# Four-head value projection from 512-wide weight chunks, three-deep weight staging in half tiles, norm buffers moved into yT, and attention fillers rescheduled around the new chunk order

A Trainium2 kernel in Tile, reviewed for correctness before it was run.

## The reference

~~~python
import math
import jax, jax.numpy as jnp
from jax import lax
import numpy as np
D_MODEL = 1024
BATCH = 1
SEQ = 512
DEPTH = 2
EXPAND = 2
BRANCH = EXPAND * D_MODEL
N_HEADS = 16
QK_HALF = 64
V_DIM = 2 * QK_HALF
QK_WIDTH = N_HEADS * 2 * QK_HALF
N_MIXERS = 2
CHUNK = 128
SGU_GROUPS = 16
SGU_GROUP_DIM = BRANCH // SGU_GROUPS
N_BUCKETS = 32
MAX_DISTANCE = 128
Q_BLOCK = 128
EPS = 1e-6
N_ATTN = (DEPTH + 1) // 2
N_SGU = DEPTH // 2
kernel_name = "hybrid_diffattn_chunked_sgu"
def rms_norm(x, g):
    xf = x.astype(jnp.float32)
    y = xf * lax.rsqrt(jnp.mean(xf * xf, axis=-1, keepdims=True) + EPS)
    return (y * g.astype(jnp.float32)).astype(x.dtype)
def t5_bucket(rel):
    n = jnp.maximum(-rel, 0)
    max_exact = N_BUCKETS // 2
    nf = jnp.maximum(n, 1).astype(jnp.float32)
    large = max_exact + (jnp.log(nf / max_exact) / math.log(MAX_DISTANCE / max_exact)
                         * (N_BUCKETS - max_exact)).astype(jnp.int32)
    large = jnp.minimum(large, N_BUCKETS - 1)
    return jnp.where(n < max_exact, n, large)
def diff_attention_branch(h, w_in, lq1, lk1, lq2, lk2, subln_g, rel_bias, lam_init):
    B, S, _ = h.shape
    proj = h @ w_in
    q = proj[..., :QK_WIDTH].reshape(B, S, N_HEADS, 2, QK_HALF)
    k = proj[..., QK_WIDTH:2 * QK_WIDTH].reshape(B, S, N_HEADS, 2, QK_HALF)
    v = proj[..., 2 * QK_WIDTH:2 * QK_WIDTH + BRANCH].reshape(B, S, N_HEADS, V_DIM)
    gate = proj[..., 2 * QK_WIDTH + BRANCH:]
    lam = (jnp.exp(jnp.sum(lq1.astype(jnp.float32) * lk1.astype(jnp.float32)))
           - jnp.exp(jnp.sum(lq2.astype(jnp.float32) * lk2.astype(jnp.float32))) + lam_init)
    q = q.transpose(3, 0, 2, 1, 4)
    k = k.transpose(3, 0, 2, 1, 4)
    v = v.transpose(0, 2, 1, 3)
    k1, k2 = k[0], k[1]
    nb = S // Q_BLOCK
    qb = q.reshape(2, B, N_HEADS, nb, Q_BLOCK, QK_HALF).transpose(3, 0, 1, 2, 4, 5)
    k_pos = jnp.arange(S, dtype=jnp.int32)
    scale = QK_HALF ** -0.5
    table = rel_bias.astype(jnp.float32)
    def block(args):
        i, q_i = args
        q_pos = i * Q_BLOCK + jnp.arange(Q_BLOCK, dtype=jnp.int32)
        rel = k_pos[None, :] - q_pos[:, None]
        bias = table[t5_bucket(rel)].transpose(2, 0, 1)
        causal = rel <= 0
        def probs(qq, kk):
            s = jnp.einsum('bhqd,bhkd->bhqk', qq, kk).astype(jnp.float32) * scale + bias
            s = jnp.where(causal, s, -jnp.inf)
            return jax.nn.softmax(s, axis=-1)
        a = probs(q_i[0], k1) - lam * probs(q_i[1], k2)
        return jnp.einsum('bhqk,bhkd->bhqd', a.astype(v.dtype), v)
    o = lax.map(block, (jnp.arange(nb, dtype=jnp.int32), qb))
    o = o.transpose(1, 0, 3, 2, 4).reshape(B, S, N_HEADS, V_DIM)
    o = rms_norm(o, subln_g) * (1.0 - lam_init)
    o = o.reshape(B, S, BRANCH)
    return o * jax.nn.silu(gate)
def spatial_gating_branch(h, w_in, v_gain, w_s, b_s):
    B, S, _ = h.shape
    proj = h @ w_in
    u = proj[..., :BRANCH]
    v = rms_norm(proj[..., BRANCH:2 * BRANCH], v_gain)
    gate = proj[..., 2 * BRANCH:]
    v = v.reshape(B, S // CHUNK, CHUNK, SGU_GROUPS, SGU_GROUP_DIM)
    causal = jnp.tril(jnp.ones((CHUNK, CHUNK), dtype=bool))
    w = jnp.where(causal[None], w_s, jnp.zeros((), w_s.dtype))
    y = jnp.einsum('gts,bcsgd->bctgd', w, v) + b_s.T[:, :, None]
    y = y.reshape(B, S, BRANCH)
    return u * y * jax.nn.silu(gate)
def setup_inputs(seed: int = 0) -> dict:
    key = jax.random.key(seed)
    ks = jax.random.split(key, 17)
    f32 = jnp.float32
    n = lambda k, shape, s: jax.random.normal(k, shape, f32) * s
    return {
        "x": n(ks[0], (BATCH, SEQ, D_MODEL), 1.0),
        "rel_bias": n(ks[1], (N_BUCKETS, N_HEADS), 0.5),
        "attn_norm": 1.0 + n(ks[2], (N_ATTN, D_MODEL), 0.02),
        "attn_w_in": n(ks[3], (N_ATTN, D_MODEL, 2 * QK_WIDTH + 2 * BRANCH), D_MODEL ** -0.5),
        "attn_lam_q1": n(ks[4], (N_ATTN, QK_HALF), 0.1),
        "attn_lam_k1": n(ks[5], (N_ATTN, QK_HALF), 0.1),
        "attn_lam_q2": n(ks[6], (N_ATTN, QK_HALF), 0.1),
        "attn_lam_k2": n(ks[7], (N_ATTN, QK_HALF), 0.1),
        "attn_subln": 1.0 + n(ks[8], (N_ATTN, V_DIM), 0.02),
        "attn_w_out": n(ks[9], (N_ATTN, BRANCH, D_MODEL), BRANCH ** -0.5),
        "sgu_norm": 1.0 + n(ks[10], (N_SGU, D_MODEL), 0.02),
        "sgu_w_in": n(ks[11], (N_SGU, D_MODEL, 3 * BRANCH), D_MODEL ** -0.5),
        "sgu_v_norm": 1.0 + n(ks[12], (N_SGU, BRANCH), 0.02),
        "sgu_w_s": n(ks[13], (N_SGU, SGU_GROUPS, CHUNK, CHUNK), CHUNK ** -0.5),
        "sgu_b_s": 1.0 + n(ks[14], (N_SGU, SGU_GROUPS, CHUNK), 0.02),
        "sgu_w_out": n(ks[15], (N_SGU, BRANCH, D_MODEL), BRANCH ** -0.5),
        "final_norm": 1.0 + n(ks[16], (D_MODEL,), 0.02),
    }
def reference(x, rel_bias, attn_norm, attn_w_in, attn_lam_q1, attn_lam_k1, attn_lam_q2,
              attn_lam_k2, attn_subln, attn_w_out, sgu_norm, sgu_w_in, sgu_v_norm, sgu_w_s,
              sgu_b_s, sgu_w_out, final_norm):
    for i in range(DEPTH):
        j = i // N_MIXERS
        if i % N_MIXERS == 0:
            lam_init = 0.8 - 0.6 * math.exp(-0.3 * i)
            h = rms_norm(x, attn_norm[j])
            y = diff_attention_branch(h, attn_w_in[j], attn_lam_q1[j], attn_lam_k1[j],
                                      attn_lam_q2[j], attn_lam_k2[j], attn_subln[j],
                                      rel_bias, lam_init)
            x = x + y @ attn_w_out[j]
        else:
            h = rms_norm(x, sgu_norm[j])
            y = spatial_gating_branch(h, sgu_w_in[j], sgu_v_norm[j], sgu_w_s[j], sgu_b_s[j])
            x = x + y @ sgu_w_out[j]
    return rms_norm(x, final_norm)
_drawn_inputs = setup_inputs
def setup_inputs(seed=0):
    import zlib
    import numpy as np
    out = dict(_drawn_inputs(seed))
    spreads = {}
    factors = {'attn_lam_k1': 3.421,
     'attn_lam_q2': 3.625,
     'attn_subln': 5.257,
     'sgu_norm': 3.438,
     'sgu_v_norm': 8.0,
     'sgu_b_s': 6.214,
     'final_norm': 2.856}
    for name, (base, spread) in spreads.items():
        noise = np.random.default_rng([zlib.crc32(name.encode()), seed]).standard_normal(out[name].shape)
        drawn = base * np.exp(spread * noise) if base else spread * noise
        out[name] = __import__('jax').numpy.asarray(drawn.astype(out[name].dtype))
    for name, factor in factors.items():
        out[name] = (out[name] * factor).astype(out[name].dtype)
    return out
~~~

## The kernel before

This version passed the check below.

~~~python
import math
from contextlib import ExitStack
import numpy as np
import concourse.bass as bass
import concourse.tile as tile
from concourse import mybir
from concourse.masks import make_identity
F32 = mybir.dt.float32
F32R = mybir.dt.float32r
I32 = mybir.dt.int32
AF = mybir.ActivationFunctionType
ALU = mybir.AluOpType
P = 128
D = 1024
S = 512
BR = 2048
NH = 16
HALF = 64
NB = S // P
KD = D // P
KB = BR // P
NBUCK = 32
MAXD = 128
EPS = 1e-6
LAM_INIT = 0.8 - 0.6 * math.exp(0.0)
NEG = -3.0e38
TLEN = 640
def bucket_onehot():
    n = (S - 1) - np.arange(TLEN)
    nn = np.maximum(n, 0)
    half = NBUCK // 2
    nf = np.maximum(nn, 1).astype(np.float32)
    large = half + (
        np.log(nf / np.float32(half)) / np.float32(math.log(MAXD / half)) * np.float32(NBUCK - half)
    ).astype(np.int32)
    large = np.minimum(large, NBUCK - 1)
    b = np.where(nn < half, nn, large)
    b = np.where(n < 0, NBUCK, b)
    oh = np.zeros((NBUCK + 1, TLEN), np.float32)
    oh[b, np.arange(TLEN)] = 1.0
    return oh
def build(ctx, tc, x, rel_bias, attn_norm, w_in, lq1, lk1, lq2, lk2, subln, w_out,
          sgu_norm, sgu_w_in, sgu_v_norm, sgu_w_s, sgu_b_s, sgu_w_out, final_norm, onehot, out):
    nc = tc.nc
    def pool(name, bufs, **kw):
        return ctx.enter_context(tc.tile_pool(name=name, bufs=bufs, **kw))
    const = pool("const", 1)
    wraw = pool("wraw", 2)
    wsp = pool("wsp", 2)
    act = pool("act", 1)
    small = pool("small", 3)
    psum = pool("psum", 8, space=bass.MemoryType.PSUM)
    dram = pool("dram", 1, space=bass.MemoryType.DRAM)
    def bank(name):
        return psum.tile([P, S], F32, tag="ps", name=name)
    def in_src(w, n0):
        return w[0, :, n0:n0 + 2 * P].rearrange("(k p) n -> p k n", p=P), [KD, 2 * P]
    def wide_src(w, c, n0):
        return w[0, c * S:(c + 1) * S, n0:n0 + S].rearrange("(k p) n -> p k n", p=P), [4, S]
    chunks = []
    for p in range(NH // 2):
        for base in (2 * BR, 0, BR):
            chunks.append(in_src(w_in, base + p * 2 * P))
        if p == 0:
            for c in range(NH // 2):
                chunks.append(in_src(w_in, 3 * BR + c * 2 * P))
    for m in range(2):
        for c in range(4):
            chunks.append(wide_src(w_out, c, m * S))
    for c in range(2 * BR // S):
        chunks.append(wide_src(sgu_w_in, c % 2, BR + c // 2 * S))
    for c in range(NH // 2):
        for base in (2 * BR, 0):
            chunks.append(in_src(sgu_w_in, base + c * 2 * P))
    for m in range(2):
        for c in range(4):
            chunks.append(wide_src(sgu_w_out, c, m * S))
    raws, splits = {}, {}
    PIECES = 4
    def load(i):
        if i < len(chunks) and i not in raws:
            src, shape = chunks[i]
            raws[i] = wraw.tile([P] + shape, F32, tag="raw", name="raw")
            n = shape[0] // (2 if i == 0 else 1)
            for k in range(0, shape[0], n):
                nc.sync.dma_start(raws[i][:, k:k + n], src[:, k:k + n])
    def split(i, piece):
        if i >= len(chunks):
            return
        load(i)
        shape = chunks[i][1]
        if i not in splits:
            splits[i] = [wsp.tile([P] + shape, F32R, tag=t, name=t) for t in ("hi", "lo")] + [0]
        hi, lo, done = splits[i]
        if piece < done:
            return
        splits[i][2] = piece + 1
        n = shape[0] // PIECES
        sl = slice(piece * n, (piece + 1) * n)
        nc.scalar.copy(hi[:, sl], raws[i][:, sl])
        eng = nc.gpsimd if i < 2 else nc.vector
        eng.tensor_tensor(lo[:, sl], raws[i][:, sl], hi[:, sl].bitcast(F32), ALU.subtract)
    class Chunk:
        def __init__(self, i, n):
            for p in range(PIECES):
                split(i, p)
            load(i + 1)
            load(i + 2)
            self.i, self.n, self.t = i, n, 0
            self.hi, self.lo = splits[i][0], splits[i][1]
        def tick(self):
            self.t += 1
            for p in range(PIECES):
                if self.t >= self.n * (p + 1) // (PIECES + 1):
                    split(self.i + 1, p)
    xr = const.tile([P, NB, D], F32, name="xr")
    gb = const.tile([P, D], F32, name="gb")
    xv = x[0].rearrange("(b p) d -> p b d", p=P)
    nc.sync.dma_start(xr[:, 0, :], xv[:, 0, :])
    nc.sync.dma_start(gb, attn_norm.broadcast_to([P, D]))
    nc.sync.dma_start(xr[:, 1, :], xv[:, 1, :])
    load(0)
    for b in range(2, NB):
        nc.sync.dma_start(xr[:, b, :], xv[:, b, :])
    ident = const.tile([P, P], F32, name="ident")
    make_identity(nc, ident)
    flip = const.tile([P, P], F32, name="flip")
    nc.vector.tensor_copy(flip, ident[:, ::-1])
    MAGIC = 1597463007.0 - 2.0 ** 22 - 2.0 ** 30
    def newton(dst, v, n):
        y = small.tile([P, n], F32, name=f"ry{n}")
        u = small.tile([P, n], F32, name=f"ru{n}")
        nc.vector.tensor_scalar(y.bitcast(I32), v.bitcast(I32), -0.5, MAGIC, ALU.mult, ALU.add)
        for it in range(3):
            if n == 1:
                nc.vector.scalar_tensor_tensor(u, y, v, y, ALU.mult, ALU.mult)
            else:
                nc.vector.tensor_tensor(u, y, v, ALU.mult)
                nc.vector.tensor_tensor(u, u, y, ALU.mult)
            nc.vector.scalar_tensor_tensor(dst if it == 2 else y, u, 1.5, y, ALU.add, ALU.mult)
    def rsqrt(dst, ssum, n, scale):
        v = small.tile([P, n], F32, name=f"rv{n}")
        nc.vector.tensor_scalar(v, ssum, -0.5 * scale, -0.5 * EPS, ALU.mult, ALU.add)
        newton(dst, v, n)
    hT = [act.tile([P, KD, S], F32R, name=f"hT{i}") for i in range(2)]
    yT = act.tile([P, KB, S], F32, name="yT")
    junk = act.tile([P, S], F32, name="junk")
    sq = [[const.tile([P, 2], F32, name=f"sq{r}_{b}") for b in range(NB)] for r in range(3)]
    hv = [{}, {}, {}]
    def square(r, b, m=None):
        sl = slice(0, D) if m is None else slice(m * S, (m + 1) * S)
        c = 0 if m is None else m
        drop = yT[:, KB - 2:KB, :].rearrange("p k n -> p (k n)") if m is None else junk
        nc.scalar.activation(drop, xr[:, b, sl], AF.Square, accum_out=sq[r][b][:, c:c + 1])
        if c == 0:
            hv[r][b] = const.tile([P, 1], F32, name=f"hv{r}_{b}")
    def row_scale(r, b, halves):
        rs = small.tile([P, 1], F32, name="rs")
        if halves:
            nc.vector.scalar_tensor_tensor(hv[r][b], sq[r][b][:, 1:2], -0.5 / D, hv[r][b], ALU.mult, ALU.add)
        else:
            half_mean(r, b)
        newton(rs, hv[r][b], 1)
        return rs
    def half_mean(r, b):
        nc.vector.tensor_scalar(hv[r][b], sq[r][b][:, 0:1], -0.5 / D, -0.5 * EPS, ALU.mult, ALU.add)
    hi_last, hT_last, xs_last = [None], [None], [None]
    def norm_rows(r, b):
        rs = row_scale(r, b, r > 0)
        xs = small.tile([P, D], F32, name="xs", bufs=2)
        for m in range(2):
            ms = slice(m * S, (m + 1) * S)
            xs_last[0] = nc.vector.scalar_tensor_tensor(xs[:, ms], xr[:, b, ms], rs, gb[:, ms], ALU.mult, ALU.mult)
        sl = slice(b * P, (b + 1) * P)
        for q in range(KD // 4):
            pt = bank("ptx")
            for j in range(4):
                k = 4 * q + j
                nc.tensor.transpose(pt[:, j * P:(j + 1) * P], xs[:, k * P:(k + 1) * P], ident)
            pq = pt.rearrange("p (j n) -> p j n", n=P)
            hi_last[0] = nc.scalar.copy(hT[0][:, 4 * q:4 * q + 4, sl], pq)
            hT_last[0] = nc.vector.tensor_tensor(hT[1][:, 4 * q:4 * q + 4, sl], pq, hT[0][:, 4 * q:4 * q + 4, sl].bitcast(F32),
                                    ALU.subtract)
    def proj_t(ps, w, c):
        cs = slice(c * P, (c + 1) * P)
        for k in range(KD):
            nc.tensor.matmul(ps, lhsT=w.hi[:, k, cs], rhs=hT[0][:, k, :], start=(k == 0), stop=False)
            nc.tensor.matmul(ps, lhsT=w.hi[:, k, cs], rhs=hT[1][:, k, :], start=False, stop=False)
            nc.tensor.matmul(ps, lhsT=w.lo[:, k, cs], rhs=hT[0][:, k, :], start=False, stop=(k == KD - 1))
            w.tick()
            yield
    def proj_n(ps, w, b, lo_last=False):
        bs = slice(b * P, (b + 1) * P)
        terms = ((0, w.hi), (0, w.lo), (1, w.hi))
        if lo_last:
            order = [(k, t) for t in (0, 2) for k in range(KD)] + [(k, 1) for k in range(KD)]
        else:
            order = [(k, t) for k in range(KD) for t in range(3)]
        n = len(order)
        for i, (k, t) in enumerate(order):
            a, m = terms[t]
            nc.tensor.matmul(ps, lhsT=hT[a][:, k, bs], rhs=m[:, k, :], start=(i == 0), stop=(i == n - 1))
            if i % 6 == 5:
                w.tick()
                yield
    def out_half(i0, m, store, cs=range(4), acc=None, finish=None):
        for c in cs:
            w = Chunk(i0 + c, 16)
            yh, yl = store(c)
            for i in range(4):
                k = 4 * c + i
                nc.scalar.copy(yh[:, i], yT[:, k, :])
                nc.vector.tensor_tensor(yl[:, i], yT[:, k, :], yh[:, i].bitcast(F32), ALU.subtract)
            for b in range(NB):
                bs = slice(b * P, (b + 1) * P)
                for j in range(4):
                    k = 4 * c + j
                    nc.tensor.matmul(acc[b], lhsT=yh[:, j, bs], rhs=w.hi[:, j, :], start=(k == 0), stop=False)
                    nc.tensor.matmul(acc[b], lhsT=yh[:, j, bs], rhs=w.lo[:, j, :], start=False, stop=False)
                    nc.tensor.matmul(acc[b], lhsT=yl[:, j, bs], rhs=w.hi[:, j, :], start=False, stop=(k == KB - 1))
                    w.tick()
                    yield
                if c == 3:
                    finish(b)
    def run(g):
        for _ in g:
            pass
    def hT_store(c):
        o = 4 * (c % 2)
        return hT[0][:, o:o + 4, :], hT[1][:, o:o + 4, :]
    def residual(r, m, acc):
        def finish(b):
            ms = slice(m * S, (m + 1) * S)
            add = nc.vector.tensor_tensor(xr[:, b, ms], acc[b], xr[:, b, ms], ALU.add)
            square(r, b, m)
            if m == 0:
                half_mean(r, b)
            return add
        return finish
    scope = tc.tile_pool(name="att", bufs=2)
    att = scope.__enter__()
    QKV = {}
    def prepare(r, b):
        for bb in ([0, 1] if b == 0 else [b + 1]):
            if bb < NB:
                square(r, bb)
        norm_rows(r, b)
    def project_pair(p, norm=None):
        i0 = 3 * p + (NH // 2 if p else 0)
        if norm is not None:
            prepare(norm, 0)
            with tc.issue_after(xs_last[0].ins):
                for piece in range(PIECES):
                    split(i0, piece)
        w = Chunk(i0, 16)
        v = att.tile([P, NB, 2 * P], F32, name="v")
        for bb in range(2):
            ps = bank("psv")
            for i in range(2):
                b = 2 * bb + i
                for u, _ in enumerate(proj_n(ps[:, i * 2 * P:(i + 1) * 2 * P], w, b, norm is not None and b == 0)):
                    yield
                    if norm is not None and u == 1 and b + 1 < NB:
                        prepare(norm, b + 1)
            nc.scalar.copy(v[:, 2 * bb:2 * bb + 2, :], ps.rearrange("p (b n) -> p b n", b=2))
        qk = []
        for which in range(2):
            w = Chunk(i0 + 1 + which, 16)
            for j in range(2):
                ps = bank("psqk")
                yield from proj_t(ps, w, j)
                th = att.tile([P, NB, P], F32R, tag="qkh", name="qkh", bufs=6)
                tl = att.tile([P, NB, P], F32R, tag="qkl", name="qkl", bufs=6)
                sc = HALF ** -0.5 if which == 0 else 1.0
                pr = ps.rearrange("p (b n) -> p b n", b=NB)
                if which == 0:
                    pr = pr[:, :, ::-1]
                nc.scalar.activation(th, pr, AF.Copy, scale=sc)
                nc.vector.scalar_tensor_tensor(tl, pr, sc, th.bitcast(F32), ALU.mult, ALU.subtract)
                qk.append((th, tl))
        QKV[p] = qk, v
    run(project_pair(0, 0))
    late = ExitStack()
    for last in (hi_last[0], hT_last[0]):
        late.enter_context(tc.issue_after(last.ins))
    setup = tc.tile_pool(name="setup", bufs=1)
    stp = setup.__enter__()
    lt = stp.tile([P, 4, HALF], F32, name="lt")
    for i, t in enumerate((lq1, lk1, lq2, lk2)):
        nc.scalar.dma_start(lt[:, i, :], t.broadcast_to([P, HALF]))
    lj = stp.tile([P, HALF], F32, name="lj")
    ls = const.tile([P, 2], F32, name="ls")
    for i in range(2):
        nc.vector.tensor_tensor_reduce(out=lj, in0=lt[:, 2 * i, :], in1=lt[:, 2 * i + 1, :], scale=1.0,
                                       scalar=0.0, op0=ALU.mult, op1=ALU.add, accum_out=ls[:, i:i + 1])
    le = const.tile([P, 2], F32, name="le")
    neglam = const.tile([P, 1], F32, name="neglam")
    NV = KB + 1
    vecs = stp.tile([NV, P], F32, name="vecs")
    nc.scalar.dma_start(vecs[0:KB], sgu_v_norm.rearrange("o (k p) -> (o k) p", p=P))
    nc.scalar.dma_start(vecs[KB:NV], subln)
    pv = bank("pv")
    nc.tensor.transpose(pv[:, 0:NV], vecs, ident[0:NV, 0:NV])
    cols = const.tile([P, NV], F32, name="cols")
    nc.vector.tensor_copy(cols, pv[:, 0:NV])
    gv = cols[:, 0:KB]
    gsub = const.tile([P, 1], F32, name="gsub")
    nc.vector.tensor_scalar(gsub, cols[:, KB:NV], 1.0 - LAM_INIT, None, ALU.mult)
    tabx = stp.tile([NBUCK + 1, NH], F32, name="tabx")
    nc.vector.memset(tabx[NBUCK:NBUCK + 1], NEG)
    nc.scalar.dma_start(tabx[0:NBUCK], rel_bias)
    oh = yT[0:NBUCK + 1, 0:2, :].rearrange("p k n -> p (k n)")[:, 0:TLEN]
    nc.scalar.dma_start(oh, onehot)
    tb = dram.tile([NH, TLEN], F32, name="tb")
    for c in range(2):
        pt = bank("pt")
        sl = slice(c * (TLEN // 2), (c + 1) * (TLEN // 2))
        nc.tensor.matmul(pt[0:NH, 0:TLEN // 2], lhsT=tabx, rhs=oh[:, sl], start=True, stop=True)
        tbs = stp.tile([NH, TLEN // 2], F32, name="tbs")
        nc.vector.tensor_copy(tbs, pt[0:NH, 0:TLEN // 2])
        nc.scalar.dma_start(tb[:, sl], tbs)
    setup.__exit__(None, None, None)
    late.close()
    for c in range(NH // 2):
        w = Chunk(3 + c, 16)
        for j in range(2):
            ps = bank("psg")
            run(proj_t(ps, w, j))
            nc.scalar.activation(yT[:, 2 * c + j, :], ps, AF.Silu)
    nc.scalar.activation(le, ls, AF.Exp)
    nc.vector.tensor_tensor(neglam, le[:, 1:2], le[:, 0:1], ALU.subtract)
    nc.vector.tensor_scalar(neglam, neglam, -LAM_INIT, None, ALU.add)
    class Head:
        def __init__(self, h):
            self.h = h
            qk, self.v = QKV[h // 2]
            self.q, self.k = qk[h % 2], qk[2 + h % 2]
            self.bias = self.po = None
            self.left = NB
        def need_bias(self):
            if self.bias is None:
                self.bias = att.tile([P, S], F32, name="bias")
                nc.gpsimd.dma_start(self.bias, bass.AP(tensor=tb.tensor, offset=tb.offset + self.h * TLEN,
                                                       ap=[[1, P], [1, S]]))
        def normalise(self):
            ssq = small.tile([P, NB], F32, name="ssq")
            self.on = att.tile([P, NB, P], F32, name="on")
            for ii in range(NB):
                nc.scalar.activation(self.on[:, ii, :], self.po[:, ii * P:(ii + 1) * P], AF.Square,
                                     accum_out=ssq[:, ii:ii + 1])
            rs = small.tile([P, NB], F32, name="rso")
            rsqrt(rs, ssq, NB, 1.0 / P)
            nc.vector.tensor_tensor(self.on, self.po.rearrange("p (b n) -> p b n", b=NB),
                                    rs.unsqueeze(2).broadcast_to([P, NB, P]), ALU.mult)
        def close(self):
            pt = bank("pto")
            for i in range(NB):
                nc.tensor.transpose(pt[:, i * P:(i + 1) * P], self.on[:, i, :], flip)
            nc.vector.scalar_tensor_tensor(yT[:, self.h, :], pt, gsub, yT[:, self.h, :], ALU.mult, ALU.mult)
    class Group:
        def __init__(self, *parts):
            self.parts, col = [], 0
            for hd, i in parts:
                n = (i + 1) * P
                self.parts.append((hd, i, slice(col, col + n)))
                col += n
            self.width = col
        def scores(self):
            m = len(self.parts)
            ps = [bank("pss") for _ in range(2)]
            for hd, i, cs in self.parts:
                hd.need_bias()
                for t, (a, c) in enumerate(((0, 0), (0, 1), (1, 0))):
                    for f in range(2):
                        fs = slice(f * HALF, (f + 1) * HALF)
                        nc.tensor.matmul(ps[f][:, cs], lhsT=hd.q[a][fs, i],
                                         rhs=hd.k[c][fs, 0:i + 1].rearrange("p b n -> p (b n)"),
                                         start=(t == 0), stop=(t == 2))
            self.e = e = [att.tile([P, S], F32, name=f"e{f}", bufs=3 - f) for f in range(2)]
            nm = small.tile([P, 4], F32, name="nm")
            l = small.tile([P, 4], F32, name="l")
            for j, (hd, i, cs) in enumerate(self.parts):
                n = (i + 1) * P
                for f in range(2):
                    col = slice(2 * j + f, 2 * j + f + 1)
                    nc.vector.tensor_tensor_reduce(out=e[f][:, cs], in0=ps[f][:, cs], in1=hd.bias[:, S - n:S],
                                                   scale=-1.0, scalar=-NEG, op0=ALU.add, op1=ALU.min,
                                                   accum_out=nm[:, col])
                    nc.scalar.activation(e[f][:, cs], e[f][:, cs], AF.Exp, scale=-1.0, bias=nm[:, col],
                                         accum_out=l[:, col])
            r = small.tile([P, 4], F32, name="r")
            r2 = small.tile([P, 2], F32, name="r2")
            nc.vector.reciprocal(r[:, 0:2 * m], l[:, 0:2 * m])
            nc.vector.tensor_scalar(r2[:, 0:m], r[:, 1:2 * m:2], neglam, None, ALU.mult)
            for j, (hd, i, cs) in enumerate(self.parts):
                nc.vector.tensor_scalar(e[0][:, cs], e[0][:, cs], r[:, 2 * j:2 * j + 1], None, ALU.mult)
                nc.vector.scalar_tensor_tensor(e[0][:, cs], e[1][:, cs], r2[:, j:j + 1], e[0][:, cs],
                                               ALU.mult, ALU.add)
        def flip(self):
            pa = bank("pa")
            for c in range(0, self.width, P):
                nc.tensor.transpose(pa[:, c:c + P], self.e[0][:, c:c + P], ident)
            self.at = att.tile([P, S], F32, name="at", bufs=3)
            nc.scalar.copy(self.at[:, 0:self.width], pa[:, 0:self.width])
        def values(self):
            for hd, i, cs in self.parts:
                if hd.po is None:
                    hd.po = bank("po")
                j = hd.h % 2
                for b in range(i + 1):
                    c = cs.start + b * P
                    nc.tensor.matmul(hd.po[:, i * P:(i + 1) * P], lhsT=self.at[:, c:c + P],
                                     rhs=hd.v[:, b, j * P:(j + 1) * P], start=(b == 0), stop=(b == i))
                hd.left -= 1
                if hd.left == 0:
                    hd.normalise()
    def attention_steps(heads):
        one, two = heads
        groups = [Group((one, 3)), Group((one, 2), (one, 0)), Group((one, 1), (two, 1)), Group((two, 3)),
                  Group((two, 2), (two, 0))]
        slots = [[] for _ in range(len(groups) + 5)]
        for t, g in enumerate(groups):
            slots[t].append((2, g.scores))
            slots[t + 2].append((0, g.flip))
            slots[t + 3].append((1, g.values))
        slots[7].append((3, one.close))
        slots[9].append((3, two.close))
        return [[f for _, f in sorted(sl, key=lambda z: z[0])] for sl in slots]
    def interleave(slots, filler, units):
        n = len(slots)
        done = 0
        for t, sl in enumerate(slots):
            for f in sl:
                f()
            want = units * (t + 1) // n
            while done < want:
                if next(filler, StopIteration) is StopIteration:
                    break
                done += 1
        run(filler)
    for p in range(1, NH // 2):
        interleave(attention_steps([Head(2 * p - 2), Head(2 * p - 1)]), project_pair(p), 48)
    i0 = NH // 2 + 3 * (NH // 2)
    acc = [bank(f"acc{b}") for b in range(NB)]
    interleave(attention_steps([Head(NH - 2), Head(NH - 1)]), out_half(i0, 0, hT_store, range(3), acc), 48)
    scope.__exit__(None, None, None)
    run(out_half(i0, 0, hT_store, [3], acc, residual(1, 0, acc)))
    yps = tc.tile_pool(name="yp", bufs=2)
    yp = yps.__enter__()
    def yp_store(c):
        return [yp.tile([P, 4, S], F32R, tag=t, name=t) for t in ("yh", "yl")]
    acc = [bank(f"acc{b}") for b in range(NB)]
    nc.scalar.dma_start(gb, sgu_norm.broadcast_to([P, D]))
    run(out_half(i0 + 4, 1, yp_store, range(4), acc, residual(1, 1, acc)))
    yps.__exit__(None, None, None)
    scope = tc.tile_pool(name="sgu", bufs=2)
    sp = scope.__enter__()
    wsn = yT[:, 0:4, :].rearrange("p k (g s) -> p (k g) s", s=P)
    nc.gpsimd.dma_start(wsn, sgu_w_s[0].rearrange("g t s -> t g s"))
    nc.gpsimd.affine_select(wsn, wsn, pattern=[[0, KB], [-1, P]], compare_op=ALU.is_ge, fill=0.0, base=0,
                            channel_multiplier=1)
    bs_bc = sp.tile([P, KB * P], F32, name="bs_bc", bufs=1)
    nc.gpsimd.dma_start(bs_bc, sgu_b_s.rearrange("o g t -> o (g t)").broadcast_to([P, KB * P]))
    wst = sp.tile([P, KB, P], F32, name="wst", bufs=1)
    i0 += 8
    vn = sp.tile([P, NB, BR], F32, name="vn", bufs=1)
    vss = const.tile([P, NB, BR // S], F32, name="vss")
    acc = {}
    norm_rows(1, 0)
    for c in range(2 * BR // S):
        w = Chunk(i0 + c, 16)
        for b in range(NB):
            bs = slice(b * P, (b + 1) * P)
            if c % 2 == 0:
                acc[b] = bank("vacc")
            for j in range(4):
                k = 4 * (c % 2) + j
                nc.tensor.matmul(acc[b], lhsT=hT[0][:, k, bs], rhs=w.hi[:, j, :], start=(k == 0), stop=False)
                nc.tensor.matmul(acc[b], lhsT=hT[0][:, k, bs], rhs=w.lo[:, j, :], start=False, stop=False)
                nc.tensor.matmul(acc[b], lhsT=hT[1][:, k, bs], rhs=w.hi[:, j, :], start=False, stop=(k == KD - 1))
                w.tick()
                if c == 0 and j == 1 and b + 1 < NB:
                    norm_rows(1, b + 1)
            if c % 2:
                nc.scalar.activation(junk, acc[b], AF.Square, accum_out=vss[:, b, c // 2:c // 2 + 1])
                nc.vector.tensor_copy(vn[:, b, c // 2 * S:(c // 2 + 1) * S], acc[b])
        if 3 <= c < 3 + KB // 4:
            q = c - 3
            pt = bank("ptw")
            for j in range(4):
                nc.tensor.transpose(pt[:, j * P:(j + 1) * P], wsn[:, 4 * q + j, :], ident)
            nc.vector.tensor_copy(wst[:, 4 * q:4 * q + 4, :], pt.rearrange("p (g t) -> p g t", t=P))
    vs = small.tile([P, NB], F32, name="vs")
    vrs = const.tile([P, NB], F32, name="vrs")
    nc.vector.tensor_reduce(vs, vss, mybir.AxisListType.X, ALU.add)
    rsqrt(vrs, vs, NB, 1.0 / BR)
    for b in range(NB):
        nc.vector.tensor_scalar(vn[:, b, :], vn[:, b, :], vrs[:, b:b + 1], None, ALU.mult)
    i0 += 8
    for c in range(KB // 2):
        w = Chunk(i0 + 2 * c, 16)
        sg = []
        for j in range(2):
            ps = bank("psgt")
            run(proj_t(ps, w, j))
            sg.append(sp.tile([P, S], F32, name="sg", bufs=3))
            nc.scalar.activation(sg[j], ps, AF.Silu)
        w = Chunk(i0 + 2 * c + 1, 16)
        for j in range(2):
            g = 2 * c + j
            py = bank("psy")
            for b in range(NB):
                nc.tensor.matmul(py[:, b * P:(b + 1) * P], lhsT=vn[:, b, g * P:(g + 1) * P], rhs=wst[:, g, :],
                                 start=True, stop=True)
            yb = sp.tile([P, NB, P], F32, name="yb")
            bb = bs_bc[:, g * P:(g + 1) * P].unsqueeze(1).broadcast_to([P, NB, P])
            nc.vector.scalar_tensor_tensor(yb, py.rearrange("p (b t) -> p b t", b=NB), gv[:, g:g + 1], bb,
                                           ALU.mult, ALU.add)
            ybf = yb.rearrange("p b t -> p (b t)")
            nc.vector.tensor_tensor(ybf, ybf, sg[j], ALU.mult)
            ps = bank("psu")
            run(proj_t(ps, w, j))
            nc.vector.tensor_tensor(yT[:, g, :], ps, ybf, ALU.mult)
    i0 += 16
    scope.__exit__(None, None, None)
    yps = tc.tile_pool(name="yp2", bufs=2)
    yp = yps.__enter__()
    fin = yp.tile([P, D], F32, name="fin", bufs=1)
    nc.scalar.dma_start(fin, final_norm.rearrange("(o d) -> o d", o=1).broadcast_to([P, D]))
    acc = [bank(f"acc{b}") for b in range(NB)]
    run(out_half(i0, 0, hT_store, range(4), acc, residual(2, 0, acc)))
    for b in range(NB):
        nc.vector.tensor_tensor(xr[:, b, 0:S], xr[:, b, 0:S], fin[:, 0:S], ALU.mult)
    ov = out[0].rearrange("(b p) d -> p b d", p=P)
    acc = [bank(f"acc{b}") for b in range(NB)]
    last = residual(2, 1, acc)
    def emit(b):
        rs = row_scale(2, b, True)
        nc.scalar.activation(xr[:, b, 0:S], xr[:, b, 0:S], AF.Copy, scale=rs)
        nc.vector.scalar_tensor_tensor(xr[:, b, S:D], xr[:, b, S:D], rs, fin[:, S:D], ALU.mult, ALU.mult)
        for m in range(2):
            nc.sync.dma_start(ov[:, b, m * S:(m + 1) * S], xr[:, b, m * S:(m + 1) * S])
    def finish(b):
        add = last(b)
        if b < NB - 2:
            emit(b)
        elif b == NB - 1:
            emit(b - 1)
            with tc.issue_after(add.ins):
                emit(b)
    run(out_half(i0 + 4, 1, yp_store, range(4), acc, finish))
    yps.__exit__(None, None, None)
_INS = ["x", "rel_bias", "attn_norm", "attn_w_in", "attn_lam_q1", "attn_lam_k1", "attn_lam_q2", "attn_lam_k2",
        "attn_subln", "attn_w_out", "sgu_norm", "sgu_w_in", "sgu_v_norm", "sgu_w_s", "sgu_b_s", "sgu_w_out",
        "final_norm"]
def kernel(**inputs):
    import concourse.bacc as bacc
    from concourse.bass_utils import run_bass_kernel_spmd
    nc = bacc.Bacc("TRN2", target_bir_lowering=False, num_devices=1)
    arrays, args = {}, []
    named = [(n, np.ascontiguousarray(inputs[n])) for n in _INS] + [("onehot", bucket_onehot())]
    for name, a in named:
        arrays[f"in_{name}"] = a
        args.append(nc.dram_tensor(f"in_{name}", a.shape, mybir.dt.from_np(a.dtype), kind="ExternalInput").ap())
    args.append(nc.dram_tensor("out_y", (1, S, D), F32, kind="ExternalOutput").ap())
    with tile.TileContext(nc) as tc, ExitStack() as ctx:
        build(ctx, tc, *args)
    r = run_bass_kernel_spmd(nc, [arrays], core_ids=[0])
    return r.results[0]["out_y"]
~~~

## The change

The value projection now runs for four heads at once, with 512-column weight chunks shared across a pair of attention steps. After group 0, each group's two value chunks stay resident while two row blocks are projected beside one head pair and two beside the next. To make room for a third split-weight slot, raw weights are staged in half tiles, and the norm gain and scaled rows move into unused parts of `yT`. The output projection starts inside the last-but-one attention interleave, so the final head pairs have an even supply of matmuls.

~~~diff
--- before.py
+++ after.py
@@ -44,10 +44,10 @@
     nc = tc.nc
     def pool(name, bufs, **kw):
         return ctx.enter_context(tc.tile_pool(name=name, bufs=bufs, **kw))
     const = pool("const", 1)
-    wraw = pool("wraw", 2)
-    wsp = pool("wsp", 2)
+    wraw = pool("wraw", 3)
+    wsp = pool("wsp", 3)
     act = pool("act", 1)
     small = pool("small", 3)
     psum = pool("psum", 8, space=bass.MemoryType.PSUM)
     dram = pool("dram", 1, space=bass.MemoryType.DRAM)
@@ -57,14 +57,25 @@
         return w[0, :, n0:n0 + 2 * P].rearrange("(k p) n -> p k n", p=P), [KD, 2 * P]
     def wide_src(w, c, n0):
         return w[0, c * S:(c + 1) * S, n0:n0 + S].rearrange("(k p) n -> p k n", p=P), [4, S]
     chunks = []
-    for p in range(NH // 2):
-        for base in (2 * BR, 0, BR):
-            chunks.append(in_src(w_in, base + p * 2 * P))
-        if p == 0:
-            for c in range(NH // 2):
-                chunks.append(in_src(w_in, 3 * BR + c * 2 * P))
+    def add_values(g):
+        first = len(chunks)
+        chunks.extend(wide_src(w_in, c, 2 * BR + g * S) for c in range(2))
+        return first
+    def add_pair(p):
+        first = len(chunks)
+        chunks.extend(in_src(w_in, base + p * 2 * P) for base in (0, BR))
+        return first
+    v_at, qk_at = {0: add_values(0)}, {0: add_pair(0)}
+    gate_at = len(chunks)
+    for c in range(NH // 2):
+        chunks.append(in_src(w_in, 3 * BR + c * 2 * P))
+    for p in range(1, NH // 2):
+        qk_at[p] = add_pair(p)
+        if p % 2 and p < NH // 2 - 1:
+            v_at[p // 2 + 1] = add_values(p // 2 + 1)
+    out_at = len(chunks)
     for m in range(2):
         for c in range(4):
             chunks.append(wide_src(w_out, c, m * S))
     for c in range(2 * BR // S):
@@ -79,12 +90,14 @@
     PIECES = 4
     def load(i):
         if i < len(chunks) and i not in raws:
             src, shape = chunks[i]
-            raws[i] = wraw.tile([P] + shape, F32, tag="raw", name="raw")
-            n = shape[0] // (2 if i == 0 else 1)
-            for k in range(0, shape[0], n):
-                nc.sync.dma_start(raws[i][:, k:k + n], src[:, k:k + n])
+            n = shape[0] // 2
+            raws[i] = [wraw.tile([P, n, shape[1]], F32, tag="raw", name="raw") for _ in range(2)]
+            m = n // (2 if i == 0 else 1)
+            for h, raw in enumerate(raws[i]):
+                for k in range(0, n, m):
+                    nc.sync.dma_start(raw[:, k:k + m], src[:, h * n + k:h * n + k + m])
     def split(i, piece):
         if i >= len(chunks):
             return
         load(i)
@@ -96,11 +109,11 @@
             return
         splits[i][2] = piece + 1
         n = shape[0] // PIECES
         sl = slice(piece * n, (piece + 1) * n)
-        nc.scalar.copy(hi[:, sl], raws[i][:, sl])
-        eng = nc.gpsimd if i < 2 else nc.vector
-        eng.tensor_tensor(lo[:, sl], raws[i][:, sl], hi[:, sl].bitcast(F32), ALU.subtract)
+        raw = raws[i][piece // 2][:, piece % 2 * n:(piece % 2 + 1) * n]
+        nc.scalar.copy(hi[:, sl], raw)
+        nc.vector.tensor_tensor(lo[:, sl], raw, hi[:, sl].bitcast(F32), ALU.subtract)
     class Chunk:
         def __init__(self, i, n):
             for p in range(PIECES):
                 split(i, p)
@@ -112,17 +125,24 @@
             self.t += 1
             for p in range(PIECES):
                 if self.t >= self.n * (p + 1) // (PIECES + 1):
                     split(self.i + 1, p)
+    yT0 = act.tile([P, KB, S], F32, name="yT")
     xr = const.tile([P, NB, D], F32, name="xr")
-    gb = const.tile([P, D], F32, name="gb")
+    gb = yT0[:, 8:10, :].rearrange("p k n -> p (k n)")
     xv = x[0].rearrange("(b p) d -> p b d", p=P)
+    grow = yT0[0:1, 0:2, :].rearrange("p k n -> p (k n)")
     nc.sync.dma_start(xr[:, 0, :], xv[:, 0, :])
-    nc.sync.dma_start(gb, attn_norm.broadcast_to([P, D]))
-    nc.sync.dma_start(xr[:, 1, :], xv[:, 1, :])
+    nc.scalar.dma_start(grow, attn_norm)
     load(0)
-    for b in range(2, NB):
+    for b in range(1, NB):
         nc.sync.dma_start(xr[:, b, :], xv[:, b, :])
+    ones = const.tile([1, P], F32, name="ones")
+    nc.vector.memset(ones, 1.0)
+    for m in range(2):
+        pg = bank("pg")
+        nc.tensor.matmul(pg, lhsT=ones, rhs=grow[:, m * S:(m + 1) * S], start=True, stop=True)
+        nc.scalar.copy(gb[:, m * S:(m + 1) * S], pg)
     ident = const.tile([P, P], F32, name="ident")
     make_identity(nc, ident)
     flip = const.tile([P, P], F32, name="flip")
     nc.vector.tensor_copy(flip, ident[:, ::-1])
@@ -142,9 +162,9 @@
         v = small.tile([P, n], F32, name=f"rv{n}")
         nc.vector.tensor_scalar(v, ssum, -0.5 * scale, -0.5 * EPS, ALU.mult, ALU.add)
         newton(dst, v, n)
     hT = [act.tile([P, KD, S], F32R, name=f"hT{i}") for i in range(2)]
-    yT = act.tile([P, KB, S], F32, name="yT")
+    yT = yT0
     junk = act.tile([P, S], F32, name="junk")
     sq = [[const.tile([P, 2], F32, name=f"sq{r}_{b}") for b in range(NB)] for r in range(3)]
     hv = [{}, {}, {}]
     def square(r, b, m=None):
@@ -166,9 +186,9 @@
         nc.vector.tensor_scalar(hv[r][b], sq[r][b][:, 0:1], -0.5 / D, -0.5 * EPS, ALU.mult, ALU.add)
     hi_last, hT_last, xs_last = [None], [None], [None]
     def norm_rows(r, b):
         rs = row_scale(r, b, r > 0)
-        xs = small.tile([P, D], F32, name="xs", bufs=2)
+        xs = yT[:, 4 + 2 * (b % 2):6 + 2 * (b % 2), :].rearrange("p k n -> p (k n)")
         for m in range(2):
             ms = slice(m * S, (m + 1) * S)
             xs_last[0] = nc.vector.scalar_tensor_tensor(xs[:, ms], xr[:, b, ms], rs, gb[:, ms], ALU.mult, ALU.mult)
         sl = slice(b * P, (b + 1) * P)
@@ -238,35 +258,47 @@
             return add
         return finish
     scope = tc.tile_pool(name="att", bufs=2)
     att = scope.__enter__()
-    QKV = {}
     def prepare(r, b):
         for bb in ([0, 1] if b == 0 else [b + 1]):
             if bb < NB:
                 square(r, bb)
         norm_rows(r, b)
-    def project_pair(p, norm=None):
-        i0 = 3 * p + (NH // 2 if p else 0)
+    QK, V = {}, {}
+    def project_values(g, blocks, norm=None):
+        i0 = v_at[g]
         if norm is not None:
             prepare(norm, 0)
             with tc.issue_after(xs_last[0].ins):
                 for piece in range(PIECES):
                     split(i0, piece)
-        w = Chunk(i0, 16)
-        v = att.tile([P, NB, 2 * P], F32, name="v")
-        for bb in range(2):
-            ps = bank("psv")
-            for i in range(2):
-                b = 2 * bb + i
-                for u, _ in enumerate(proj_n(ps[:, i * 2 * P:(i + 1) * 2 * P], w, b, norm is not None and b == 0)):
-                    yield
-                    if norm is not None and u == 1 and b + 1 < NB:
-                        prepare(norm, b + 1)
-            nc.scalar.copy(v[:, 2 * bb:2 * bb + 2, :], ps.rearrange("p (b n) -> p b n", b=2))
+        if blocks[0] == 0:
+            V[g] = att.tile([P, NB, S], F32, name="v"), [Chunk(i0, 8), None]
+        v, w = V[g]
+        for two in (blocks[i:i + 2] for i in range(0, len(blocks), 2)):
+            ps = {b: bank("psv") for b in two}
+            for half in range(2):
+                if w[half] is None:
+                    w[half] = Chunk(i0 + 1, 24)
+                for b in two:
+                    bs = slice(b * P, (b + 1) * P)
+                    for j in range(4):
+                        k = 4 * half + j
+                        for a, m in ((0, w[half].hi), (0, w[half].lo), (1, w[half].hi)):
+                            nc.tensor.matmul(ps[b], lhsT=hT[a][:, k, bs], rhs=m[:, j, :],
+                                             start=(k == 0 and a == 0 and m is w[half].hi),
+                                             stop=(k == KD - 1 and a == 1))
+                        w[half].tick()
+                        yield
+                        if norm is not None and j == 1 and b + 1 < NB and half == b // 2:
+                            prepare(norm, b + 1)
+            for b in two:
+                nc.scalar.copy(v[:, b, :], ps[b])
+    def project_qk(p):
         qk = []
         for which in range(2):
-            w = Chunk(i0 + 1 + which, 16)
+            w = Chunk(qk_at[p] + which, 16)
             for j in range(2):
                 ps = bank("psqk")
                 yield from proj_t(ps, w, j)
                 th = att.tile([P, NB, P], F32R, tag="qkh", name="qkh", bufs=6)
@@ -277,10 +309,11 @@
                     pr = pr[:, :, ::-1]
                 nc.scalar.activation(th, pr, AF.Copy, scale=sc)
                 nc.vector.scalar_tensor_tensor(tl, pr, sc, th.bitcast(F32), ALU.mult, ALU.subtract)
                 qk.append((th, tl))
-        QKV[p] = qk, v
-    run(project_pair(0, 0))
+        QK[p] = qk
+    run(project_values(0, range(NB), 0))
+    run(project_qk(0))
     late = ExitStack()
     for last in (hi_last[0], hT_last[0]):
         late.enter_context(tc.issue_after(last.ins))
     setup = tc.tile_pool(name="setup", bufs=1)
@@ -321,9 +354,9 @@
         nc.scalar.dma_start(tb[:, sl], tbs)
     setup.__exit__(None, None, None)
     late.close()
     for c in range(NH // 2):
-        w = Chunk(3 + c, 16)
+        w = Chunk(gate_at + c, 16)
         for j in range(2):
             ps = bank("psg")
             run(proj_t(ps, w, j))
             nc.scalar.activation(yT[:, 2 * c + j, :], ps, AF.Silu)
@@ -332,9 +365,9 @@
     nc.vector.tensor_scalar(neglam, neglam, -LAM_INIT, None, ALU.add)
     class Head:
         def __init__(self, h):
             self.h = h
-            qk, self.v = QKV[h // 2]
+            qk, self.v = QK[h // 2], V[h // 4][0]
             self.q, self.k = qk[h % 2], qk[2 + h % 2]
             self.bias = self.po = None
             self.left = NB
         def need_bias(self):
@@ -343,9 +376,9 @@
                 nc.gpsimd.dma_start(self.bias, bass.AP(tensor=tb.tensor, offset=tb.offset + self.h * TLEN,
                                                        ap=[[1, P], [1, S]]))
         def normalise(self):
             ssq = small.tile([P, NB], F32, name="ssq")
-            self.on = att.tile([P, NB, P], F32, name="on")
+            self.on = att.tile([P, NB, P], F32, name="on", bufs=1)
             for ii in range(NB):
                 nc.scalar.activation(self.on[:, ii, :], self.po[:, ii * P:(ii + 1) * P], AF.Square,
                                      accum_out=ssq[:, ii:ii + 1])
             rs = small.tile([P, NB], F32, name="rso")
@@ -399,15 +432,15 @@
         def flip(self):
             pa = bank("pa")
             for c in range(0, self.width, P):
                 nc.tensor.transpose(pa[:, c:c + P], self.e[0][:, c:c + P], ident)
-            self.at = att.tile([P, S], F32, name="at", bufs=3)
+            self.at = att.tile([P, S], F32, name="at", bufs=2)
             nc.scalar.copy(self.at[:, 0:self.width], pa[:, 0:self.width])
         def values(self):
             for hd, i, cs in self.parts:
                 if hd.po is None:
                     hd.po = bank("po")
-                j = hd.h % 2
+                j = hd.h % NB
                 for b in range(i + 1):
                     c = cs.start + b * P
                     nc.tensor.matmul(hd.po[:, i * P:(i + 1) * P], lhsT=self.at[:, c:c + P],
                                      rhs=hd.v[:, b, j * P:(j + 1) * P], start=(b == 0), stop=(b == i))
@@ -422,12 +455,12 @@
         for t, g in enumerate(groups):
             slots[t].append((2, g.scores))
             slots[t + 2].append((0, g.flip))
             slots[t + 3].append((1, g.values))
-        slots[7].append((3, one.close))
+        slots[6].append((3, one.close))
         slots[9].append((3, two.close))
         return [[f for _, f in sorted(sl, key=lambda z: z[0])] for sl in slots]
-    def interleave(slots, filler, units):
+    def interleave(slots, filler, units, drain=True):
         n = len(slots)
         done = 0
         for t, sl in enumerate(slots):
             for f in sl:
@@ -436,23 +469,40 @@
             while done < want:
                 if next(filler, StopIteration) is StopIteration:
                     break
                 done += 1
-        run(filler)
-    for p in range(1, NH // 2):
-        interleave(attention_steps([Head(2 * p - 2), Head(2 * p - 1)]), project_pair(p), 48)
-    i0 = NH // 2 + 3 * (NH // 2)
-    acc = [bank(f"acc{b}") for b in range(NB)]
-    interleave(attention_steps([Head(NH - 2), Head(NH - 1)]), out_half(i0, 0, hT_store, range(3), acc), 48)
+        if drain:
+            run(filler)
+    i0 = out_at
+    acc = {}
+    def last_units():
+        yield from project_qk(NH // 2 - 1)
+        for b in range(NB):
+            acc[b] = bank(f"acc{b}")
+        yield from out_half(i0, 0, hT_store, range(3), acc)
+    def units(p):
+        if p % 2:
+            yield from project_qk(p)
+            yield from project_values(p // 2 + 1, range(2))
+        else:
+            yield from project_values(p // 2, range(2, NB))
+            yield from project_qk(p)
+    rest = last_units()
+    for p in range(1, NH // 2 + 1):
+        steps = attention_steps([Head(2 * p - 2), Head(2 * p - 1)])
+        if p < NH // 2 - 1:
+            interleave(steps, units(p), 48)
+        else:
+            interleave(steps, rest, 40, p == NH // 2)
     scope.__exit__(None, None, None)
     run(out_half(i0, 0, hT_store, [3], acc, residual(1, 0, acc)))
     yps = tc.tile_pool(name="yp", bufs=2)
     yp = yps.__enter__()
     def yp_store(c):
         return [yp.tile([P, 4, S], F32R, tag=t, name=t) for t in ("yh", "yl")]
     acc = [bank(f"acc{b}") for b in range(NB)]
+    run(out_half(i0 + 4, 1, yp_store, range(4), acc, residual(1, 1, acc)))
     nc.scalar.dma_start(gb, sgu_norm.broadcast_to([P, D]))
-    run(out_half(i0 + 4, 1, yp_store, range(4), acc, residual(1, 1, acc)))
     yps.__exit__(None, None, None)
     scope = tc.tile_pool(name="sgu", bufs=2)
     sp = scope.__enter__()
     wsn = yT[:, 0:4, :].rearrange("p k (g s) -> p (k g) s", s=P)
~~~

## The check

The check is the build for the chip, then a run in the instruction-level simulator with its race detector on. The run must end, and the outputs must be finite and agree with the reference within bounds. The ways it can end:

A. it passes
B. a data race: two accesses to the same memory (SBUF, PSUM or DRAM) that nothing orders, a PSUM bank conflict among them
C. a semaphore race: a wait that different increments can meet, or an increment or clear that is not ordered with a wait and can change what the wait sees
D. deadlock or hang: instructions wait on each other for ever, whether the build finds the cycle, the simulator stops, or the run times out
E. NaN or inf turns up in an output or on the way
F. wrong values: finite, but they differ from the reference by more than the check allows
G. a read of memory that was never written or still holds another tile's data, or an access out of bounds
H. the build refuses the kernel: no space, an operand or instruction that the hardware rules do not allow, or a check of the builder such as low-precision accumulation
I. the chip stops the program with an error

## The review, before the run

**Least trusted: the order of `prepare` and the first value projection.** `run(project_values(0, range(NB), 0))` visits row blocks in pairs `[0,1]` and `[2,3]`. Within each pair, `half` is the outer loop and `b` the inner one. Rows are normalised under `if norm is not None and j == 1 and b + 1 < NB and half == b // 2`.

- Before the loops, `prepare(norm, 0)` writes block 0 of `hT`.
- At half 0, b=0, j=1, block 1 is written. At half 0, b=1, j=1, block 2 is written. Both come in time.
- In the pair `[2,3]`, half 0, b=2 needs `half == 1`, so nothing is prepared. Half 0, b=3 then issues its matmuls with `lhsT=hT[a][:, k, bs]`, k=0..3, on columns 384..511. Block 3 is written only at half 1, b=2, j=1.

No other call writes block 3 earlier; `prepare(norm, 2)` only squares row block 3. Twelve matmuls therefore read `hT` bytes that nothing has written. Tile follows program order, so the later write waits for these reads and cannot be moved ahead of them. `hT` has its own `act` slots, so the bytes are the simulator's NaN fill. The first matmul puts NaN in `ps[3]`, the rest accumulate onto it, and `v[:, 3, :]` becomes NaN for heads 0..3.

**SBUF space, the second doubt.** Counted per partition with 32-byte padding:

| Pool | Bytes |
|---|---|
| const | 19008 |
| wraw | 12288 |
| wsp | 49152 |
| act | 67584 |
| small | 1248 |
| att | 61440 |
| setup | 3136 |

The sum is 213856. The Trainium skill's SBUF page gives about 208 KiB usable, which is 212992. Without padding the sum is about 212328 and fits. It also fits if `setup` does not coexist with all of `att`. This could stop the build first.

**Raw half tiles.** There are three slots and two tiles per chunk. Half b of chunk i+2 waits for half a of chunk i+1, whose two split pieces come later in the code. Those splits run on ACT and DVE and do not depend on the waiting DMA, so there is no cycle.

**Split weights.** Chunks i0, i0+1 and i0+2 are live at once and fill three slots. Chunk i0+3 waits for the half-0 reads of blocks 2 and 3, which precede it.

**Chunk indices.** The order is v0, qk0, gates, qk1, v1, qk2, qk3, v2, qk4, qk5, v3, qk6, qk7, out. It matches the order of use. The columns `2 * BR + g * S` with `hd.h % NB` select the right head.

**Accumulation.** Each block has its own bank. Start is only at k=0 with a=0 and hi; stop is only on the last a=1 term. This is sound.

**PSUM banks.** With four `acc` banks held in the last pair, slot 4 needs `po`, two `pss` and the accumulators, about seven of eight.

**Smaller att buffers.** `on` with one slot is closed at step 6, before the second head normalises at step 7. `at` has at most two live tiles.

**QK and V lifetimes.** `V[2]` replaces `V[0]` during p=3, after heads 0..3 finish at p=2. The generator resumes after unit 32, so `QK[7]` exists before `Head(14)`.

**hT reuse.** `out_half` writes `hT` only after `project_qk(7)`, the last projection reader.

**Aliases in yT.** `gb` uses 8:10, `xs` 4:8, the square drop 14:16, and `grow` and `oh` 0:2. The reload of `gb` now follows the last `out_half` read of `yT`. Tile orders the overlaps.

**Numerics.** The three-term hi/lo products are unchanged. The gain broadcast by a ones matmul is fp32.

Block 3 is a proven fault. It is by cause an unwritten read, and the simulator's NaN fill should show it as NaN on the way.

Chances: A 3%, B 2%, C 1%, D 5%, E 38%, F 3%, G 28%, H 19%, I 1%.
Forecast: E.

## The result

The version was refused by the build.

~~~text
ValueError: Not enough space for pool "setup" with 3.0625 kb per partition, max_allocated=0 in MemoryType.SB. There was 2.0625 kb per partition left
  Pool allocated at kernel.py:320
  line 616, in kernel: with tile.TileContext(nc) as tc, ExitStack() as ctx:
~~~

## The repair

A later version passed the same check. Against the failing version:

~~~diff
--- before.py
+++ after.py
@@ -290,7 +290,7 @@
                                              stop=(k == KD - 1 and a == 1))
                         w[half].tick()
                         yield
-                        if norm is not None and j == 1 and b + 1 < NB and half == b // 2:
+                        if norm is not None and j == 1 and b + 1 < NB and half == 0:
                             prepare(norm, b + 1)
             for b in two:
                 nc.scalar.copy(v[:, b, :], ps[b])
@@ -318,10 +318,10 @@
         late.enter_context(tc.issue_after(last.ins))
     setup = tc.tile_pool(name="setup", bufs=1)
     stp = setup.__enter__()
-    lt = stp.tile([P, 4, HALF], F32, name="lt")
+    lt = yT[:, 12, 0:4 * HALF].rearrange("p (i h) -> p i h", i=4)
     for i, t in enumerate((lq1, lk1, lq2, lk2)):
         nc.scalar.dma_start(lt[:, i, :], t.broadcast_to([P, HALF]))
-    lj = stp.tile([P, HALF], F32, name="lj")
+    lj = yT[:, 12, 4 * HALF:5 * HALF]
     ls = const.tile([P, 2], F32, name="ls")
     for i in range(2):
         nc.vector.tensor_tensor_reduce(out=lj, in0=lt[:, 2 * i, :], in1=lt[:, 2 * i + 1, :], scale=1.0,
@@ -349,7 +349,7 @@
         pt = bank("pt")
         sl = slice(c * (TLEN // 2), (c + 1) * (TLEN // 2))
         nc.tensor.matmul(pt[0:NH, 0:TLEN // 2], lhsT=tabx, rhs=oh[:, sl], start=True, stop=True)
-        tbs = stp.tile([NH, TLEN // 2], F32, name="tbs")
+        tbs = yT[0:NH, 10 + c, 0:TLEN // 2]
         nc.vector.tensor_copy(tbs, pt[0:NH, 0:TLEN // 2])
         nc.scalar.dma_start(tb[:, sl], tbs)
     setup.__exit__(None, None, None)
~~~

## Which parts matter

Each of these was run through the same check:

- only the part of the repair at lines 293 to 293 (from `if norm is not None and j == 1 and b + 1 < NB and half == b // 2:`) of the failing version: was refused by the build, as before
- only the part of the repair at lines 321 to 324 (from `lt = stp.tile([P, 4, HALF], F32, name="lt")`) of the failing version: read memory that it had not written, or went out of bounds ("RuntimeError: Attempt to read data for sbuf tensor hT0_103 (id: 13) accessed memory that's uninitialized")
- only the part of the repair at lines 352 to 352 (from `tbs = stp.tile([NH, TLEN // 2], F32, name="tbs")`) of the failing version: read memory that it had not written, or went out of bounds ("RuntimeError: Attempt to read data for sbuf tensor hT0_103 (id: 13) accessed memory that's uninitialized")
- the repair without its part at lines 293 to 293 (from `if norm is not None and j == 1 and b + 1 < NB and half == b // 2:`) of the failing version: read memory that it had not written, or went out of bounds ("RuntimeError: Attempt to read data for sbuf tensor hT0_103 (id: 13) accessed memory that's uninitialized")
- the repair without its part at lines 321 to 324 (from `lt = stp.tile([P, 4, HALF], F32, name="lt")`) of the failing version: passed the check
- the repair without its part at lines 352 to 352 (from `tbs = stp.tile([NH, TLEN // 2], F32, name="tbs")`) of the failing version: passed the check

## Why

The build refuses the pool opened by `stp = setup.__enter__()` because the changed kernel leaves too little SBUF beside the pools already open.

**The request.** Per partition, the tiles of `setup` are:

- `lt`: 4 × 64 × 4 = 1024 bytes
- `lj`: 256
- `vecs`: 512
- `tabx`: 64
- `tbs`: 320 × 4 = 1280, both trips sharing one slot

The sum is 3136 bytes, the 3.0625 kb of the message. 2.0625 kb, or 2112 bytes, was left, so the pool is 1024 bytes short.

**How the space went.** The diff changes the budget as follows:

| Change | Bytes |
|---|---|
| `wsp` 2 to 3 slots, hi and lo | +16384 |
| `wraw` two 8192-byte to three 4096-byte slots | −4096 |
| `v` doubled in width, two slots | +8192 |
| `gb` moved into `yT` | −4096 |
| `xs` moved into `yT` | −8192 |
| `on` 2 to 1, `at` 3 to 2 | −4096 |
| `ones` | +512 |

The net is +4608 bytes. Added back to the reported 2112, this gives the earlier version about 6720 bytes for the same 3136-byte pool, or 3584 to spare. The change made several savings, but they fall 4608 bytes short of its growth, which is 1024 more than was spare.

`setup` is opened after `att = scope.__enter__()` and closed before the `scope.__exit__` that follows attention, so the two are open together. The reported remainder agrees, to within 160 bytes, with `att` holding its full size then.

**What the repair does about it.** Placing `lt` and `lj` in `yT[:, 12, ...]` takes 1280 bytes out of the pool. Placing `tbs` in `yT[0:NH, 10 + c, ...]` takes out another 1280. Either leaves 1856 bytes, which fits in 2112. The runs agree: with the `half` line repaired, either move alone passes. Each is a real saving, since those rows of `yT` are first filled by the gate loop afterwards. The second move is only spare room.

**A second fault behind it.** The line `half == b // 2` has nothing to do with the refusal; repairing it alone leaves the build error. It is nevertheless a defect. Block 3 of `hT` is prepared only at half 1, b=2, j=1, after half 0, b=3 has read its columns. Runs with the space freed but this line kept stop with the uninitialised read of `hT0_103`. With `half == 0`, b=2 prepares block 3 before b=3 starts. Of the printed repair's parts, this line and at least one of the two moves are needed.

**Not settled.** The review's table counts 210720 bytes outside `setup`. Adding the reported 2112 gives 212832, which is 160 below 212992. Nothing shown says where those 160 bytes go.

## On a chip

The space fault cannot reach a chip, because no program is built; the tool message shows that. Were the space granted, the masked fault would do harm: by the code, twelve matmuls would read `hT` columns not yet computed and give wrong `v` rows for heads 0 to 3. The run with the space freed shows the simulator refusing that read.

## The review in hindsight

The review found both faults and chose the wrong one as first. Its own table summed to 213856 bytes against about 212,800, already about 1,000 over. It then argued that away: "Without padding the sum is about 212328 and fits. It also fits if `setup` does not coexist with all of `att`."

Neither escape was checked. The table itself had applied the 32-byte padding. Coexistence is settled by code order: `att = scope.__enter__()` stands before `setup.__enter__()`, and its `scope.__exit__` comes after attention. A difference against the passing version would also have warned, since the changed lines add 4608 bytes. Noting that this "could stop the build first" and still giving H 19% was the slip, because a refusal at build comes before any simulated read.

The trace of block 3 was correct, and the partial repairs confirm it. Even there the letter would have been wrong. The review called it "by cause an unwritten read", yet chose E for the NaN, while the simulator stopped at the read itself, which is G.

## What to carry to other kernels

When a change adds slots or widens tiles, sum every pool open at the same point per partition, and trust a sum over the limit until a line of code disproves it. A short-lived pool opened inside a large one can be the one refused, so count it beside the full size of the enclosing pool. A build refusal hides faults that only a run would show, so keep tracing loop order for reads before writes. Here freeing the space alone only uncovered the unwritten read of `hT`.
